# A change to a kernel

A Trainium2 kernel in raw Bass. Each change is traced through the code before it is run; then its result is given, and at the end why.

## The inputs

From the reference program:

~~~python
D_MODEL = 1024
BATCH = 1
SEQ = 512
DEPTH = 1
DEC_BATCH = 8
DEC_SEQ = 8
PAST_LEN = 1024
PAGE_SIZE = 128
GLA_HEADS = 4
GLA_DK = 64
GLA_DV = 128
GLA_GATE_RANK = 16
GLA_TAU = 16.0
GLA_CHUNK = 64
NSA_HEADS = 8
NSA_KV_HEADS = 2
NSA_GROUP = NSA_HEADS // NSA_KV_HEADS
NSA_HD = 64
CMP_LEN = 32
CMP_STRIDE = 16
SEL_BLOCK = 64
N_SEL = 8
WINDOW = 512
NSA_QBLOCK = 128
N_EXPERTS = 32
TOP_K = 4
D_EXPERT = 1024
SWIGLU_LIMIT = 7.0
SWIGLU_ALPHA = 1.702
MOE_BLOCK = 128
RMS_EPS = 1e-6
NEG_INF = -1e30
FORCE_SCORE = 1e4
GLA_QK_WIDTH = GLA_HEADS * GLA_DK
GLA_WIDTH = GLA_HEADS * GLA_DV
NSA_WIDTH = NSA_HEADS * NSA_HD
NSA_KV_WIDTH = 2 * NSA_KV_HEADS * NSA_HD
IN_SPLITS = (GLA_QK_WIDTH, GLA_QK_WIDTH, GLA_WIDTH, GLA_WIDTH, GLA_GATE_RANK,
             NSA_WIDTH, NSA_KV_WIDTH, NSA_KV_WIDTH, NSA_KV_WIDTH, 3 * NSA_HEADS)
D_IN = sum(IN_SPLITS)
MIX_WIDTH = GLA_WIDTH + NSA_WIDTH
kernel_name = "hymba_gla_nsa_moe_adaln_step"
~~~

The reference program's inputs, by name, type and shape:

~~~text
x_prompt: float32 [1, 512, 1024]
x_sample: float32 [8, 8, 1024]
c_prompt: float32 [1, 1024]
c_sample: float32 [8, 1024]
cache_cmp: float32 [1, 80, 128, 2, 2, 64]
cache_sel: float32 [1, 80, 128, 2, 2, 64]
state_win: float32 [1, 8, 512, 2, 2, 64]
state_gla: float32 [1, 8, 4, 64, 128]
page_table: int32 [8, 8]
w_ada: float32 [1, 1024, 6144]
b_ada: float32 [1, 6144]
g_mix: float32 [1, 1024]
g_ffn: float32 [1, 1024]
w_in: float32 [1, 1024, 2856]
w_a2: float32 [1, 16, 256]
b_a: float32 [1, 256]
g_gla: float32 [1, 128]
phi_pe: float32 [1, 2, 32, 64]
phi_w: float32 [1, 2, 2048, 64]
w_out: float32 [1, 1024, 1024]
w_router: float32 [1, 1024, 32]
b_router: float32 [1, 32]
w_gate: float32 [1, 32, 1024, 1024]
b_gate: float32 [1, 32, 1024]
w_up: float32 [1, 32, 1024, 1024]
b_up: float32 [1, 32, 1024]
w_down: float32 [1, 32, 1024, 1024]
b_down: float32 [1, 32, 1024]
g_final: float32 [1024]
~~~

## The kernel

This version passes the check below. Parts that the changes do not touch are left out, as marked.

~~~python
from contextlib import ExitStack
import numpy as np
import concourse.bass as bass
from concourse import mybir
F32 = mybir.dt.float32
F32R = mybir.dt.float32r
BF16 = mybir.dt.bfloat16
I32 = mybir.dt.int32
U32 = mybir.dt.uint32
ALU = mybir.AluOpType
ACT = mybir.ActivationFunctionType
AX = mybir.AxisListType
P = 128
D = 1024
KT = D // P
SEQ = 512
NSEQ, TS = 8, 8
NTOK = SEQ + NSEQ * TS
TILES = [(t * P, P) for t in range(SEQ // P)] + [(SEQ, NSEQ * TS)]
NT = len(TILES)
ST = NT - 1
PAST, PAGE = 1024, 128
GH, DK, DV, GRANK, CHUNK = 4, 64, 128, 16, 64
KVH, GRP, HD = 2, 4, 64
NE, TOPK, DE = 32, 4, 1024
# ... lines 26 to 44 left out
def constants():
    p = np.arange(P)[:, None]
    cols, parts, at = {}, [], 0
# ... lines 48 to 81 left out
CONST_COLS, CONST_ARRAY, N_CONST_A, N_CONST_B = constants()
class Core:
    def __init__(self, nc, ctx, io):
        self.nc, self.ctx, self.io = nc, ctx, io
        self.arena_at = (nc.sbuf_base + 31) // 32 * 32
        self.arena = ctx.enter_context(nc.sbuf_tensor("arena", [P, ARENA], F32))
        self.psum = ctx.enter_context(nc.psum_tensor("banks", [P, 8, 512], F32))
        self.top = 0
        self.sems, self.carried = [], []
    def sem(self, name, carry=False):
        s = self.nc.alloc_semaphore(name=name)
        (self.carried if carry else self.sems).append(s)
        return s
# ... lines 95 to 100 left out
    def take(self, words):
        at = self.top
        self.top += (words + 7) // 8 * 8
        return self.arena[:, at:at + words]
    def const(self, name):
        at, n = CONST_COLS[name]
        return self.consts[:, at:at + n]
class Stack:
    def __init__(self, core, at, end, tensor=None):
        self.tensor, self.at, self.end = core.arena if tensor is None else tensor, at, end
    def take(self, words):
        at = self.at
        self.at += (words + 7) // 8 * 8
        assert self.at <= self.end, (self.at, self.end)
        return self.tensor[:, at:at + words]
def linker(engine, sem, count=None):
    count = [0] if count is None else count
    def link(ins):
        count[0] += 1
        ins.then_inc(sem, 1)
        engine.wait_ge(sem, count[0])
    return link
def bcast(ap, dim, n):
    shape = list(ap.shape)
    return ap.unsqueeze(dim).to_broadcast(shape[:dim] + [n] + shape[dim:])
def project(core):
    nc, io, ps = core.nc, core.io, core.psum
    mod, proj, x, consts = core.mod, core.proj, core.x, core.consts
    ident = core.const("ident")
    own = Stack(core, core.z0, ARENA)
    CH = KT * CW
# ... lines 132 to 164 left out
    C_PS, ADA, XT = 0, 1, 4
    s_const, s_c, s_x, s_b, s_g = (core.sem(n) for n in ("const_in", "c_in", "x_in", "b_ada_in", "g_mix_in"))
# ... lines 167 to 179 left out
    core.s_const = s_const
    core.mod_d = nc.dram_tensor("modulation", [9, 6 * D], F32).ap()
    core.s_modout = core.sem("mod_out", carry=True)
    with nc.Block() as block:
        @block.sync
        def _(sp):
# ... lines 186 to 201 left out
            for t, (t0, n) in enumerate(TILES):
                src = io["x_prompt"][0, t0:t0 + n, :] if t < ST else io["x_sample"].rearrange("b t d -> (b t) d")
# ... lines 204 to 270 left out
        def _(dve):
# ... lines 272 to 311 left out
            for n in range(4):
                rows = slice(64 * (n % 2), 64 * (n % 2) + 64)
                src = ps[rows, XT + n, 0:KT * 9].rearrange("p (k s) -> p k s", k=KT)
# ... lines 315 to 339 left out
            def upper(n):
# ... lines 341 to 449 left out
def gla(core):
    nc, io, ps = core.nc, core.io, core.psum
    proj, feat, mix = core.proj, core.feat, core.mix
    ident = core.const("ident")
    own = Stack(core, core.z0, core.z1 - 2 * DV - NSEQ * 2 * DV)
    CH = SEQ // CHUNK
# ... lines 456 to 458 left out
    kt = own.take(NT * 256).rearrange("p (t n) -> p t n", t=NT)
# ... lines 460 to 474 left out
    s_zero, s_ga, s_gac = (core.sem(n) for n in ("gla_zeroed", "gate_rank_ps", "gate_rank_copied"))
# ... lines 476 to 483 left out
    core.s_kvout = core.sem("kv_stored", carry=True)
    core.n_kvout = 0
# ... lines 486 to 488 left out
    KEYS = [(4, 0, 0), (4, 1, 0), (6, 0, 1), (6, 1, 1), (5, 0, 2)]
    def keys_at(t):
        bank, i, _ = KEYS[t]
        return ps[:, bank, 256 * i:256 * i + 256].rearrange("p (j n) -> p j n", j=2)
    def att_at(t, e):
        bank, i = (e + 2 * (t // 2), t % 2) if t < ST else (4 + e, 0)
        n = TILES[t][1]
        return ps[0:n, bank, 256 * i:256 * i + 2 * n].rearrange("p (j n) -> p j n", j=2)
    def kt_at(t):
        bank, i = (6 + t // 2, t % 2) if t < ST else (4, 0)
        return ps[0:TILES[t][1], bank, 256 * i:256 * i + 256]
    def update_at(c):
        bank = (6 if c < CH // 2 else 0) + c % 2
        i = c % (CH // 2) // 2
        return ps[:, bank, 256 * i:256 * i + 256].rearrange("p (j v) -> p j v", j=2)
    def update_b_at(b):
        bank = (6 if b < NSEQ // 2 else 0) + b % (NSEQ // 2) // 2
        return ps[:, bank, 256 * (b % 2):256 * (b % 2) + 256].rearrange("p (j v) -> p j v", j=2)
    def out_at(t, e):
        bank, i = (2 + 2 * (t // 2) + e, t % 2) if t < ST else (4 + e, 0)
        return ps[0:TILES[t][1], bank, 256 * i:256 * i + 256].rearrange("p (j v) -> p j v", j=2)
    half = [slice(0, 64), slice(64, 128)]
    with nc.Block() as block:
# ... lines 512 to 563 left out
        def _(pe):
            for t, (t0, n) in enumerate(TILES):
                at = ps[0:GRANK, 6, t0:t0 + n] if t < ST else ps[0:GRANK, 7, 0:n]
# ... lines 567 to 729 left out
        def _(dve):
# ... lines 731 to 736 left out
            def move_keys(t0, n, count):
                bank = KEYS[t0][0]
# ... lines 739 to 790 left out
            def masked(t, m, count):
                dve.wait_ge(s_atp, count)
                n = TILES[t][1]
                for e in range(2):
                    if t < ST:
                        dst, src = att[:, e, t:t + 2], ps[:, e + t, :].rearrange("p (t j n) -> p t j n", t=2, j=2)
                        dst, src = dst.rearrange("p t j n -> p (t j) n"), src.rearrange("p t j n -> p (t j) n")
                        rep = 4
                    else:
                        dst, src, rep = att[0:n, e, t, :, 0:n], att_at(t, e), 2
# ... lines 801 to 820 left out
            def sum_of_squares(t0, n, rows, osb, count):
                dve.wait_ge(s_osb, osb)
                if count > 1:
                    dve.wait_ge(s_ssq, count - 1)
# ... lines 825 to 827 left out
                dve.wait_ge(s_sq, count)
                dve.reduce_sum(r4[0:rows, 0, t0:t0 + n, :], q.rearrange("p t (h v) -> p t h v", h=GH), AX.X).then_inc(s_ssq, 1)
            def decay_states():
                d = dec[:, :, 8:16].rearrange("p j b -> p b j")
                dve.tensor_tensor(ss, ss, bcast(d, 3, DV), ALU.mult).then_inc(s_dec, 1)
# ... lines 833 to 839 left out
            dve.wait_ge(s_zero, 4)
            sum_of_squares(ST, 1, 64, 2, 1)
            dve.wait_ge(s_dec, 1)
            for i in range(2):
                bank = (6, 0)[i]
# ... lines 845 to 851 left out
NTILE = NSEQ * PAST // (2 * PAGE)
SUBS = PAST // GAPS
def page_buffers(core):
    own = Stack(core, 0, core.z_consts)
    core.phi = own.take(2 * GAPS * P).rearrange("p (c l n) -> p c l n", c=2, l=GAPS)
    early = own.take(SLOTS // 2 * 512).rearrange("p (u n) -> p u n", u=SLOTS // 2)
    core.pages = [early[:, i, :] for i in range(SLOTS // 2)]
    core.pe_in = own.take(P)
    core.page_no = own.take(64).bitcast(I32)
    core.r4 = own.take(2 * GH * NT).rearrange("p (a t h) -> p a t h", a=2, t=NT)
    core.s_phi, core.s_pageno = (core.sem(n, carry=True) for n in ("phi_in", "page_numbers_in"))
    core.s_page = [[core.sem(f"page_in{i}_{u}", carry=True) for u in range(2)] for i in range(SLOTS)]
# ... lines 864 to 870 left out
def compress(core):
    nc, io, ps = core.nc, core.io, core.psum
    proj, ident = core.proj, core.const("ident")
    own = Stack(core, core.z0, core.z1)
    NB = NCMP_S
    core.kc = own.take((NSEQ + 1) * NB).rearrange("p (s n) -> p s n", n=NB)
    core.vc = own.take((NSEQ + 1) * P).rearrange("p (s n) -> p s n", n=P)
    kc, vc = core.kc, core.vc
    core.z_att = own.at
    phi, pe_in = core.phi, core.pe_in
    late = own.take(SLOTS // 2 * 512).rearrange("p (u n) -> p u n", u=SLOTS // 2)
    core.pages = pages = core.pages + [late[:, i, :] for i in range(SLOTS // 2)]
# ... lines 883 to 899 left out
    def evacuate(eng, n, copy):
        kind, i = ROUNDS[n]
        src = ps[:, n % 4, :]
# ... lines 903 to 907 left out
        if kind == "tile":
# ... lines 909 to 911 left out
            at = (i % (NTILE // 2)) * n0
# ... lines 913 to 920 left out
    with nc.Block() as block:
# ... lines 922 to 984 left out
        def _(act):
            def copy(o, s):
                return act.activation(o, s, ACT.Copy)
            def move_half(half):
                n = subs(half)
                for g in range(4):
# ... lines 991 to 995 left out
                    act.activation(part[to, c, 0:n], ps[of, 4 + g, 0:n], ACT.Copy).then_inc(s_part, 1)
            def finish(half):
                for c, dst in enumerate((kc, vT)):
# ... lines 999 to 1004 left out
                    act.activation(out, blocks, ACT.Identity, bias=pe_bias).then_inc(s_vt if c else s_kc, 1)
                    if half == 0:
                        act.activation(dst[:, NSEQ, 0:NCMP_P], whole[:, 0, c, SUB_P:SUB_P + NCMP_P], ACT.Identity,
                                       bias=pe_bias).then_inc(s_vt if c else s_kc, 1)
# ... lines 1009 to 1026 left out
        def _(dve):
# ... lines 1028 to 1035 left out
            def finish_mix(t):
# ... lines 1037 to 1039 left out
                dve.tensor_tensor(o4, o4, bcast(r4[0:n, 1, t, :], 2, DV), ALU.mult).then_inc(s_norm, 1)
                dve.wait_ge(s_norm, t + 1)
                dve.tensor_tensor(o, o, mix[0:n, t, 512:1024], ALU.mult)
            for n in range(1, FIRST, 2):
# ... lines 1044 to 1047 left out
                if n == 5:
                    dve.wait_ge(s_sq, 1)
                    dve.reduce_sum(r4[:, 0, ST - 2:ST, :], sq.rearrange("p t (h v) -> p t h v", h=GH), AX.X).then_inc(s_ssq, 1)
# ... lines 1051 to 1062 left out
def past_buffers(core):
    core.z_past = core.z1 - 4 * PAST // PAGE * 256 - 64
    top = Stack(core, core.z_past, core.z1)
    core.table = top.take(64).bitcast(I32)
    core.sel = top.take(4 * PAST // PAGE * 256).rearrange("p (u k n) -> p u k n", u=4, k=PAST // PAGE)
    core.win = core.proj[:, 0:ST, 0:SEQ // P * 256].rearrange("p u (k n) -> p u k n", k=SEQ // P)
    core.s_table = core.sem("table2_in", carry=True)
    more = core.feat.rearrange("p i n -> p (i n)")[:, GQF * NTOK:GQF * NTOK + 2 * SEQ // P * 256]
    core.more_win = more.rearrange("p (u k n) -> p u k n", u=2, k=SEQ // P)
    core.s_sel = [core.sem(f"sel_in{i}", carry=True) for i in range(HELD)]
    core.s_win = [core.sem(f"old_win_in{i}", carry=True) for i in range(HELD)]
# ... lines 1074 to 1091 left out
def prompt_attention(core):
    nc, io, ps = core.nc, core.io, core.psum
    proj, feat, mix, ident, kc, vc = core.proj, core.feat, core.mix, core.const("ident"), core.kc, core.vc
    past_buffers(core)
    own = Stack(core, core.z_att, core.z_past)
    core.gates = own.take(NT * 24).rearrange("p (t n) -> p t n", t=NT)
    core.identb = own.take(P // 2).bitcast(BF16)
    core.maskb = own.take((P + 256 + 8 + 8 * NCMP_P) // 2).bitcast(BF16)
    core.z_samp = own.at
# ... lines 1101 to 1116 left out
    s_zero, s_prep, s_ge = core.sem("prompt_kzc_zeroed"), core.sem("prompt_prep"), core.sem("gates_exp")
# ... lines 1118 to 1138 left out
    with nc.Block() as block:
        @block.gpsimd
        def _(pool):
            for h in range(KVH):
                rows = slice(64 * (1 - h), 64 * (1 - h) + 64)
                pool.memset(kzc[rows, h * NCMP_P:(h + 1) * NCMP_P], 0.0).then_inc(s_zero, 1)
# ... lines 1145 to 1155 left out
        def _(act):
# ... lines 1157 to 1166 left out
            def exps(u, b):
                nk = keys_of(u)
                act.wait_ge(s_m[b], u + 1)
                for h in range(KVH):
                    i = 2 + 2 * b + h
                    last = act.activation(pp[:, u % 2, b, h, 0:nk], ps[:, 2 * b + h, 0:nk], ACT.Exp, scale=SC,
                                          bias=mx[:, u % 2, i:i + 1], accum_out=su[:, u % 2, i:i + 1])
# ... lines 1174 to 1191 left out
        def _(dve):
            link = linker(dve, s_dve)
            dve.wait_ge(s_zero, 2)
# ... lines 1195 to 1198 left out
            at = 0
# ... lines 1200 to 1234 left out
            def finish(u):
# ... lines 1236 to 1238 left out
                dve.tensor_tensor(tmp, o, bcast(co[:, u % 2, :], 2, HD), ALU.mult).then_inc(s_ou, 1)
# ... lines 1240 to 1350 left out
def sample_attention(core):
    nc, io, ps = core.nc, core.io, core.psum
    proj, feat, mix, ident, kc, vc = core.proj, core.feat, core.mix, core.const("ident"), core.kc, core.vc
    gates, identb, maskb = core.gates, core.identb, core.maskb
    own = Stack(core, core.z_samp, core.z1 - 4 * PAST // PAGE * 256 - 64)
# ... lines 1356 to 1375 left out
    core.nsa_d = nsa_d = nc.dram_tensor("nsa_rows", [KVH, GRP, NSEQ, TS, HD], F32).ap()
# ... lines 1377 to 1386 left out
    s_zero, s_q, s_gd, s_gr = (core.sem(n) for n in ("qs_zeroed", "qs_ready", "gates_out", "gate_rows_in"))
# ... lines 1388 to 1391 left out
    s_ms, s_mw, s_es, s_ew = (core.sem(n) for n in ("sel_max", "win_max", "sel_exp", "win_exp"))
    s_pv, s_res = (core.sem(n) for n in ("pv_ps", "res_ready"))
    core.s_rout = s_rout = [core.sem(f"res_out{u}", carry=True) for u in range(2)]
    s_dve = core.sem("dve_p5")
    def evacuate(eng, n, copy):
        kind, i, r = rounds[n]
        src = ps[:, T0 + n % 3, :]
# ... lines 1399 to 1409 left out
    with nc.Block() as block:
# ... lines 1411 to 1429 left out
        def _(pool):
            pool.memset(qs, 0.0).then_inc(s_zero, 1)
            pool.memset(pc, 0.0).then_inc(s_zero, 1)
# ... lines 1433 to 1439 left out
        def _(act):
# ... lines 1441 to 1452 left out
            def exps(i):
                act.wait_ge(s_mw, i + 1)
                w, s = ws[i % 2], ss[i % 2]
                act.activation(w, w, ACT.Exp, scale=SC, bias=mx[:, i, 1:2], accum_out=su[:, i, 1:2]).then_inc(s_ew, 1)
                act.wait_ge(s_ms, i + 1)
                act.activation(s, s, ACT.Exp, scale=SC, bias=mx[:, i, 0:1], accum_out=su[:, i, 0:1]).then_inc(s_es, 1)
# ... lines 1459 to 1461 left out
            act.wait_ge(s_zero, 2)
            for i in range(NU):
                last = act.activation(pc[:, i, 0:NCMP_S], ps[:, O, CMP + i * NCMP_S:CMP + (i + 1) * NCMP_S], ACT.Exp, scale=SC,
                                      bias=mxc[:, i:i + 1], accum_out=suc[:, i:i + 1])
# ... lines 1466 to 1479 left out
        def _(dve):
# ... lines 1481 to 1488 left out
            def masked(i):
# ... lines 1490 to 1498 left out
                dve.tensor_tensor(s[:, 0:PAST].rearrange("p (k n) -> p k n", k=NBLK_S),
                                  ps[:, A:A + 2, :].rearrange("p a n -> p (a n)").rearrange("p (k n) -> p k n", k=NBLK_S),
                                  bcast(bm[:, i, :], 2, 64), ALU.add).then_inc(s_taken, 1)
# ... lines 1502 to 1504 left out
            dve.wait_ge(s_zero, 2)
# ... lines 1506 to 1537 left out
            for i in range(NU):
# ... lines 1539 to 1543 left out
                dve.wait_ge(s_ew, i + 1)
# ... lines 1545 to 1560 left out
        def _(pe):
# ... lines 1562 to 1570 left out
            def keys(i):
                for r in range(6):
# ... lines 1573 to 1580 left out
                    for k in range(4):
                        src = past_page(core, b, 4 * q + k)[:, 0:P] if q < 2 else past_window(core, b)[:, k, 0:P]
# ... lines 1583 to 1596 left out
            def turn_weights(i):
                for r in range(4):
                    n = number[("p", i, r)]
                    if r == 0:
                        pe.wait_ge(s_es, i + 1)
                        pe.wait_ge(s_ew, i + 1)
# ... lines 1603 to 1657 left out
def routing_tables(core):
    words = 3 * 512
    own = Stack(core, 0, words, core.named("routing", core.z_consts - words, words))
    core.xg = own.take(D)
    core.row_of, core.weight_of = own.take(NSLOT).bitcast(I32), own.take(NSLOT)
    core.tokens, core.none = own.take(1).bitcast(I32), own.take(1).bitcast(I32)
    core.blocks = own.take(NSLOT + 5).bitcast(I32)
    core.eye, core.unit = own.take(P), own.take(1)
    core.s_xg = core.sem("rows_gathered", carry=True)
def write_table(core, dve, link, k0, k1, bank):
    src = core.psum[:, bank, 0:2 * (k1 - k0)].rearrange("p (w k) -> p w k", w=2)
# ... lines 1669 to 1683 left out
def gather_rows(core, pool):
    pool.indirect_dma_start(core.xg, None, core.h2_d, bass.IndirectOffsetOnAxis(ap=core.tokens.bitcast(U32), axis=0),
                            bounds_check=NTOK - 1, oob_is_err=False).then_inc(core.s_xg, 16)
def output_and_router(core):
    nc, io, ps = core.nc, core.io, core.psum
    x, mix, ident = core.x, core.mix, core.const("ident")
    routing_tables(core)
    own = Stack(core, core.pf, core.z1)
    core.gate2 = own.take(2 * D).rearrange("p (w n) -> p w n", w=2)
    core.z_moe = own.at
# ... lines 1694 to 1696 left out
    core.w, core.mats, core.s_w = expert_weights(core)
    late = Stack(core, core.z_late, ARENA - N_SPLIT)
    core.at_row = at_row = late.take(NT * TOPK * P).rearrange("p (t j r) -> p t j r", t=NT, j=TOPK)
    core.at_over = at_over = late.take(NT * TOPK * 2 * OVER).rearrange("p (t j w k) -> p t j w k", t=NT, j=TOPK, w=2)
    core.tabf = late.take(NSLOT)
    core.oh = oh = late.take(NT * TOPK * NE).rearrange("p (t j e) -> p t j e", t=NT, j=TOPK)
    core.starts = late.take(NT * TOPK * NE).rearrange("p (t j e) -> p t j e", t=NT, j=TOPK)
    core.wn, core.over, core.one4, core.first, core.oidx = (
        late.take(NT * TOPK).rearrange("p (t j) -> p t j", t=NT) for _ in range(5))
    core.ostart, core.token, core.slots = late.take(NE), late.take(NT), late.take(OVER)
    wn, over, ostart = core.wn, core.over, core.ostart
    own.end = core.z_late
    wt = own.take(NT * TOPK).rearrange("p (t j) -> p t j", t=NT)
    wr = own.take(KT * NE).rearrange("p (k n) -> p k n", k=KT)
    gffn, br, junk = own.take(D), own.take(NE), own.take(D)
    h2 = own.take(2 * D).rearrange("p (u n) -> p u n", u=2)
    own = Stack(core, late.at, core.z1)
# ... lines 1714 to 1718 left out
    i8 = own.take(NT * 8).bitcast(U32).rearrange("p (t e) -> p t e", t=NT)
    i8f = own.take(NT * TOPK).rearrange("p (t e) -> p t e", t=NT)
    nv0, wsum = own.take(NT), own.take(NT)
# ... lines 1722 to 1728 stand in the diff
    ek = own.take(NSLOT + 5)
    dummy = own.take(1)
# ... lines 1731 to 1754 stand in the diff
            w_out = io["w_out"].rearrange("a (p k) n -> (a p) k n", k=KT)
            for a, sem in ((0, s_wo), (KT // 2, s_half)):
                sp.dma_start(wout[:, a:a + KT // 2, :], w_out[:, a:a + KT // 2, :]).then_inc(sem, 16)
# ... lines 1758 to 1762 left out
            for t, (t0, n) in enumerate(TILES):
                src = io["x_prompt"][0, t0:t0 + n, :] if t < ST else io["x_sample"].rearrange("b t d -> (b t) d")
                sp.dma_start(x[0:n, t, :], src).then_inc(s_x, 16)
# ... lines 1766 to 1770 left out
            for s in range(NSEQ):
                rows = slice(TS * s, TS * s + TS)
                sp.dma_start(ex[rows, 1, :, :].rearrange("p v n -> p (v n)"),
                             core.mod_d[1 + s:2 + s, 2 * D:5 * D].to_broadcast([TS, 3 * D])).then_inc(s_exps, 16)
                sp.dma_start(gate2[rows, 1, :], core.mod_d[1 + s:2 + s, 5 * D:6 * D].to_broadcast([TS, D])
# ... lines 1776 to 1786 stand in the diff
                if t == ST:
                    sp.wait_ge(s_yp, NT)
                    for i in range(LANDING):
# ... lines 1790 to 1803 stand in the diff
                    link(pool.tensor_copy(bparts[0:NE, a, :], b))
                    link(pool.tensor_tensor(b, b, bparts[0:NE, a, :], ALU.subtract))
                else:
                    pool.tensor_copy(bparts[0:NE, a, :], b).then_inc(s_bp, 1)
            pool.wait_ge(s_bp, 1)
            pool.dma_start(core.bias_d, bparts[0:NE, :, :]).then_inc(s_bo, 16)
            pool.wait_ge(s_first, 2)
            pool.wait_ge(s_tab, 1)
            pool.tensor_tensor(core.tokens, core.row_of[:, 0:1], core.none, ALU.add).then_inc(s_first, 1)
            pool.wait_ge(s_first, 3)
            for u in range(2):
                pool.wait_ge(s_h2o[u], 16 * ((NT + 1 - u) // 2))
            gather_rows(core, pool)
            pool.wait_ge(s_bo, 16)
        @block.tensor
        def _(pe):
            def to_feature_major(src, n, bank):
                v = src.rearrange("s (p k) -> s k p", k=KT)
                for kt in range(KT):
                    last = pe.transpose(ps[:, bank + kt // 4, (kt % 4) * n:(kt % 4) * n + n], v[:, kt, :], ident[0:n, 0:n])
# ... lines 1824 to 1851 left out
            def turn_rows(t):
                n = TILES[t][1]
                pe.wait_ge(s_h, t + 1)
                to_feature_major(h2[0:n, t % 2, :], n, 0).then_inc(s_htp, 1)
            def route(t):
                t0, n = TILES[t]
                pe.wait_ge(s_ht, t + 1)
                pe.wait_ge(s_rt, 32)
                if t >= 1:
                    pe.wait_ge(s_lg, t)
# ... lines 1862 to 1865 left out
            def ranks(t):
                m = TILES[t][1] if t < NT else P
                if t < NT:
                    pe.wait_ge(s_ohr, t + 1)
                if t == 0:
                    pe.wait_ge(s_wb, 1)
# ... lines 1872 to 1874 left out
                if t < NT:
                    terms.append((beforeb[0:m, 0:m], t))
                for i, (w, q) in enumerate(terms):
# ... lines 1878 to 1883 stand in the diff
                for j in range(TOPK):
                    last = pe.matmul(ps[:, 6, 0:2 * NE], at_row[0:n, t, j, :], at_exp[0:n, t, j].rearrange("p w e -> p (w e)"),
                                     start=(t == 0 and j == 0), stop=(t == NT - 1 and j == TOPK - 1))
# ... lines 1887 to 1897 left out
            pe.wait_ge(s_res, NT - 1)
            table(0)
            table(1)
# ... lines 1901 to 1911 stand in the diff
            for t, (t0, n) in enumerate(TILES):
                act.wait_ge(s_mt, t + 1)
                act.activation(mixT[:, 0:4, t0:t0 + n], ps[:, 2 * (t % 2), 0:4 * n].rearrange("p (k n) -> p k n", k=4),
                               ACT.Copy).then_inc(s_mta, 1)
            def preload():
                link(act.activation(dummy, core.const("one"), ACT.Ln))
            def rows_T(t):
                n = TILES[t][1]
                act.wait_ge(s_htp, t + 1)
                act.activation(h2T[:, :, 0:n].rearrange("p (a k) n -> p a k n", a=2),
                               ps[:, 0:2, 0:4 * n].rearrange("p a (k n) -> p a k n", k=4), ACT.Copy).then_inc(s_ht, 1)
            def weights(t):
                n = TILES[t][1]
                act.wait_ge(s_nv, t + 1)
                act.activation(wt[0:n, t, :], v8[0:n, t, 0:TOPK], ACT.Exp, bias=nv0[0:n, t:t + 1],
                               accum_out=wsum[0:n, t:t + 1]).then_inc(s_ew, 1)
            preload()
            for t, (t0, n) in enumerate(TILES):
                if t == ST:
                    act.wait_ge(s_yp, NT)
                    act.activation(junk[0:n, 512:1024], ps[64:64 + n, 4, :], ACT.Copy).then_inc(s_upper, 1)
# ... lines 1933 to 1936 left out
                link(act.activation(stat[0:n, NT + t:NT + t + 1], stat[0:n, t:t + 1], ACT.Ln,
                                    scale=1.0 / D, bias=core.const("eps")[0:n, :]))
                act.activation(stat[0:n, NT + t:NT + t + 1], stat[0:n, NT + t:NT + t + 1], ACT.Exp,
                               scale=-0.5).then_inc(s_rs, 1)
                if t >= 1:
# ... lines 1942 to 1949 stand in the diff
            link(dve.memset(ones, 1.0))
            dve.tensor_copy(beforeb, core.const("before"))
            dve.tensor_copy(onesb, bcast(core.const("one")[:, 0], 1, P)).then_inc(s_wb, 1)
            dve.tensor_copy(ek[:, 0:NE], core.const("iota_e"))
            dve.tensor_copy(core.eye, ident)
# ... lines 1955 to 1957 left out
            for m in (rank, wn, oh, over):
# ... lines 1959 to 1963 left out
            for t, (t0, n) in enumerate(TILES):
# ... lines 1965 to 1970 left out
            def choose(t):
                n = TILES[t][1]
                dve.wait_ge(s_lp, t + 1)
                dve.tensor_tensor(lg[0:n, t, :], ps[0:n, 2, 0:NE], br[0:n, :], ALU.add).then_inc(s_lg, 1)
                dve.wait_ge(s_lg, t + 1)
                link(dve.max(v8[0:n, t, :], lg[0:n, t, :]))
                dve.tensor_scalar(nv0[0:n, t:t + 1], v8[0:n, t, 0:1], -1.0, None, ALU.mult).then_inc(s_nv, 1)
                link(dve.max_index(i8[0:n, t, :], v8[0:n, t, :], lg[0:n, t, :]))
                link(dve.tensor_copy(i8f[0:n, t, :], i8[0:n, t, 0:TOPK]))
                link(dve.tensor_tensor(oh[0:n, t], bcast(core.const("iota_e")[0:n, :], 1, TOPK), bcast(i8f[0:n, t, :], 2, NE),
                                       ALU.is_equal))
                with nc.allow_low_precision(reason="sums of 0 and 1 that are 0 or 1"):
                    dve.tensor_reduce(selb[0:n, t, :], oh[0:n, t, :, :].rearrange("p j e -> p e j"), AX.X, ALU.add
                                      ).then_inc(s_ohr, 1)
            def shares(t):
# ... lines 1986 to 1992 stand in the diff
                dve.tensor_tensor(pick[0:n], oh[0:n, t], bcast(ps[0:n, 3, t * NE:(t + 1) * NE], 1, TOPK), ALU.mult
                                  ).then_inc(s_took, 1)
                dve.wait_ge(s_took, t + 1)
                link(dve.tensor_reduce(rank[0:n, t, :], pick[0:n], AX.X, ALU.add))
            def place(t):
# ... lines 1998 to 2001 left out
                for b in range(2, -(-NTOK // BLK)):
                    link(dve.scalar_tensor_tensor(over[0:n, t, :], r, float(b * BLK), over[0:n, t, :], ALU.is_ge, ALU.add))
                dve.tensor_scalar(tok4[0:n], low4[0:n], core.const("token")[0:n, t:t + 1], None, ALU.mult)
                dve.tensor_tensor(wt4[0:n], low4[0:n], wn[0:n, t, :], ALU.mult)
                link(dve.scalar_tensor_tensor(r, over[0:n, t, :], float(-BLK), r, ALU.mult, ALU.add))
                dve.tensor_tensor(at_exp[0:n, t, :, 0, :], oh[0:n, t], bcast(tok4[0:n], 2, NE), ALU.mult)
                dve.tensor_tensor(at_exp[0:n, t, :, 1, :], oh[0:n, t], bcast(wt4[0:n], 2, NE), ALU.mult)
                dve.tensor_tensor(at_row[0:n, t], bcast(core.const("iota_p")[0:n, :], 1, TOPK), bcast(r, 2, P), ALU.is_equal
                                  ).then_inc(s_place, 1)
            for t, (t0, n) in enumerate(TILES):
# ... lines 2012 to 2017 left out
                if t >= 2:
                    dve.wait_ge(s_h2o[t % 2], 16 * (t // 2))
# ... lines 2020 to 2045 left out
            dve.wait_ge(s_tb, 1)
            write_table(core, dve, link, 0, NE, 6).then_inc(s_tab, 1)
            dve.wait_ge(s_rk, NT + 1)
# ... lines 2049 to 2063 left out
def is_zero(n):
    return isinstance(n, int) and n == 0
# ... lines 2066 to 2068 left out
def expert_weights(core):
    words = ARENA - N_SPLIT - core.z_moe
    core.moe = Stack(core, 0, words, core.named("expert_buffers", core.z_moe, words))
    w = core.moe.take(LANDING * QK * D).rearrange("p (s k n) -> p s k n", s=LANDING, k=QK)
    core.moe.end = LANDING * QK * D + 5 * D
    core.z_late = core.z_moe + core.moe.end
    mats = [core.io[n].rearrange("a e (p k) n -> (a e) p k n", k=KT) for n in ("w_gate", "w_up", "w_down")]
    return w, mats, [core.sem(f"w_in{i}", carry=True) for i in range(LANDING)]
# ... lines 2077 to 2080 left out
RING_Q = 4
def experts(core):
    nc, ps = core.nc, core.psum
    blocks = core.blocks
    n_split = N_SPLIT
    split = core.named("split", ARENA - N_SPLIT, N_SPLIT)
    high, rest = [split[:, i * RING_Q * QK * D:(i + 1) * RING_Q * QK * D].rearrange("p (s k n) -> p s k n", s=RING_Q, k=QK)
                  for i in range(2)]
    xh, xl, ah, al = (split[:, n_split - (4 - i) * KT * P:n_split - (3 - i) * KT * P] for i in range(4))
# ... lines 2090 to 2103 stand in the diff
        "ones_ready", "weights_taken", "xT_ps", "xT_rounded", "xT_split"))
    s_g, s_u, s_sig, s_a, s_atp, s_ah, s_at = (core.sem(n) for n in (
        "gate_read", "up_read", "sigmoid", "act_ready", "aT_ps", "aT_rounded", "aT_split"))
    s_y, s_yo, s_t = core.sem("down_read"), core.sem("rows_added"), core.sem("swiglu_part")
    s_tok = core.sem("tokens_taken")
    s_ob, s_tab, s_dve = core.sem("overflow_ps"), core.sem("overflow_table"), core.sem("dve_p7")
    s_over = core.sem("overflow_placed")
    dve_count = [0]
# ... lines 2112 to 2118 stand in the diff
        quarter = j + (0 if prev is None else 8)
        number = j if prev is None else first_of(prev) + j
        return w[:, quarter % LANDING], quarter, number
# ... lines 2122 to 2124 left out
    with nc.Block() as block:
        @block.sync
        def _(sp):
            def expert(k):
                return sp.value_load(blocks[0:1, bass.ds(k, 1)], min_val=0, max_val=NE - 1)
            def biases(m, e, used):
                if used is not None:
# ... lines 2132 to 2138 stand in the diff
                for q in range(4):
                    sp.wait_ge(s_rest, 12 * prev + c + q + 9 - LANDING)
                    load_quarter(core, sp, e, m, q, (8 + c + q) % LANDING)
            e = expert(0)
            biases(0, e, None)
            biases(1, e, None)
            for q in range(2, 4):
# ... lines 2146 to 2162 stand in the diff
            with sp.Fori(2, nb) as k:
# ... lines 2164 to 2170 stand in the diff
        @block.gpsimd
        def _(pool):
            nb, nb1, nb2, nb3 = used_blocks(pool)
            def take_waits(sem, n):
                if not is_zero(n):
# ... lines 2176 to 2184 left out
            def take_row(n, done):
                if not is_zero(done):
                    pool.wait_ge(s_yo, 16 * done)
                pool.tensor_tensor(row_out, core.row_of[:, bass.ds(done, 1)], none, ALU.add).then_inc(s_rowo, 1)
                pool.tensor_tensor(weight_out, core.weight_of[:, bass.ds(done, 1)], none.bitcast(F32), ALU.add).then_inc(s_rowo, 1)
            def add_rows(n, done):
                pool.wait_ge(s_rowo, 2 * n)
                pool.wait_ge(s_y, n)
                take_waits(s_sum[1], done)
                pool.indirect_dma_start(core.ffn_d, bass.IndirectOffsetOnAxis(ap=row_out.bitcast(U32), axis=0), y, None,
                                        bounds_check=NTOK - 1, oob_is_err=False, compute_op=ALU.add).then_inc(s_yo, 16)
# ... lines 2196 to 2199 left out
            pool.wait_ge(s_tab, 1)
# ... lines 2201 to 2204 left out
            for n, done in ((nb2, nb3), (nb1, nb2), (nb, nb1)):
                take_row(n, done)
                add_rows(n, done)
        @block.tensor
        def _(pe):
            def start_with_bias(m, n, bank):
# ... lines 2211 to 2217 stand in the diff
                    pe.wait_ge(s_rest, before + q + 1)
                    for i in range(QK):
                        kt = QK * q + i
                        hi = [high[:, j % RING_Q, i, c * 512:(c + 1) * 512] for c in range(2)]
                        lo = [rest[:, j % RING_Q, i, c * 512:(c + 1) * 512] for c in range(2)]
                        terms = [(xs[0], hi[0], 0), (xs[0], hi[1], 1), (xs[0], lo[0], 0), (xs[0], lo[1], 1),
# ... lines 2224 to 2230 stand in the diff
                for kt in range(KT):
                    last = pe.transpose(ps[:, TB + kt // 4, (kt % 4) * P:(kt % 4 + 1) * P], v[:, kt, :], ident)
                last.then_inc(sem, 1)
            def gate(k, before):
                pe.wait_ge(s_xt, k + 1)
                if not is_zero(k):
# ... lines 2237 to 2254 left out
            def down(n, done, before):
                pe.wait_ge(s_at, n)
                if is_zero(done):
# ... lines 2258 to 2264 stand in the diff
            nb, nb1, nb2, _ = used_blocks(pe)
            gate(0, 0)
            up(0, 4)
            turn_rows(1, first=True)
            def overflow():
                pe.wait_ge(s_over, 1)
                for t, (t0, n) in enumerate(TILES):
                    for j in range(TOPK):
                        last = pe.matmul(ps[:, DB, 0:2 * OVER], core.at_row[0:n, t, j, :],
                                         core.at_over[0:n, t, j].rearrange("p w k -> p (w k)"),
                                         start=(t == 0 and j == 0), stop=(t == NT - 1 and j == TOPK - 1))
                last.then_inc(s_ob, 1)
            def step(k, prev, last=False):
                gate(k, first_of(prev))
                if is_zero(prev):
                    overflow()
                turn_act(k)
                up(k, first_of(prev) + 4)
                if not last:
                    turn_rows(k + 1)
                down(k, prev, first_of(prev) + 8)
# ... lines 2286 to 2291 left out
            down(nb, nb1, first_of(nb1))
        @block.scalar
        def _(act):
            def high_part(j, prev):
                v, quarter, number = landed(j, prev)
                act.wait_ge(s_w[quarter % LANDING], 16 * (quarter // LANDING + 1) + (0 if prev is None else 32 * prev))
                if not (prev is None and j < RING_Q):
                    act.wait_ge(s_used, number - (RING_Q - 1))
                act.activation(high[:, j % RING_Q].bitcast(F32R), v, ACT.Copy).then_inc(s_high, 1)
            def rounded(dst, sem):
                act.activation(dst.bitcast(F32R), ps[:, TB:TB + 2, :].rearrange("p b n -> p (b n)"), ACT.Copy).then_inc(sem, 1)
# ... lines 2303 to 2308 left out
            def sigmoid(k):
                act.wait_ge(s_g, k + 1)
                act.activation(s, g, ACT.Sigmoid, scale=ALPHA).then_inc(s_sig, 1)
# ... lines 2312 to 2318 stand in the diff
            high_part(0, None)
            rows_T(0)
            for j in range(1, 6):
                high_part(j, None)
            nb, nb1, nb2, _ = used_blocks(act)
# ... lines 2324 to 2331 left out
            def step(k, prev, last=False):
                for j in range(4, 8):
                    high_part(j, prev)
                sigmoid(k)
                acts_T(k)
                for j in range(8, 12):
                    high_part(j, prev)
# ... lines 2339 to 2351 left out
        def _(dve):
            nb, nb1, nb2, _ = used_blocks(dve)
            dve.memset(ones, 1.0).then_inc(s_ones, 1)
# ... lines 2355 to 2358 left out
            def rest_T(hi, lo, sem, n, out):
                dve.wait_ge(sem, n)
                dve.tensor_tensor(lo.bitcast(F32R), ps[:, TB:TB + 2, :].rearrange("p b n -> p (b n)"), hi, ALU.subtract).then_inc(out, 1)
# ... lines 2362 to 2392 left out
            def step(k, prev, last=False):
                at = first_of(prev)
# ... lines 2395 to 2397 left out
                if is_zero(prev):
                    dve.wait_ge(s_ob, 1)
                    write_table(core, dve, linker(dve, s_dve, dve_count), NE, NSLOT, DB).then_inc(s_tab, 1)
# ... lines 2401 to 2416 left out
def sums_buffers(core):
    core.f = Stack(core, core.z_late, ARENA - N_SPLIT).take(NT * D).rearrange("p (t d) -> p t d", t=NT)
    core.s_f = [core.sem(f"sums_in{t}", carry=True) for t in range(NT)]
def combine(core):
    nc, io = core.nc, core.io
    x, gate2 = core.x, core.gate2
    own = Stack(core, ARENA - N_SPLIT, ARENA)
# ... lines 2424 to 2478 left out
def build(nc, io, stages=None):
    with ExitStack() as ctx:
        core = Core(nc, ctx, io)
        core.x = core.take(NT * D).rearrange("p (t d) -> p t d", t=NT)
        core.mod = core.take(3 * 512).rearrange("p (b n) -> p b n", b=3)
        core.z_consts = core.top
        core.consts = core.take(N_CONST_A + N_CONST_B)
        core.pf = core.top
        core.proj_flat = core.take(NT * DIN)
        core.proj = core.proj_flat.rearrange("p (t n) -> p t n", t=NT)
        core.z0, core.z1 = core.top, core.top + ZONE
        mixed = Stack(core, core.z1, ARENA)
        core.mix = mixed.take(NT * D).rearrange("p (t d) -> p t d", t=NT)
        core.feat = mixed.take(NF * NTOK).rearrange("p (i n) -> p i n", i=NF)
# ... lines 2493 to 2495 left out
def kernel(**inputs):
# ... lines 2497 to 2499 left out
    arrays, io = {}, {}
    for name in INPUTS:
        a = np.ascontiguousarray(inputs[name])
        arrays["in_" + name] = a
        io[name] = nc.dram_tensor("in_" + name, a.shape, mybir.dt.from_np(a.dtype), kind="ExternalInput").ap()
    arrays["consts"] = CONST_ARRAY
    io["consts"] = nc.dram_tensor("consts", CONST_ARRAY.shape, F32, kind="ExternalInput").ap()
    for i, shape in enumerate(OUTPUTS):
        io[f"out_{i}"] = nc.dram_tensor(f"out_{i}", shape, F32, kind="ExternalOutput").ap()
# ... lines 2509 to 2511 left out
~~~

## The check

Each version is built for the chip and then run in the instruction-level simulator with its race detector on. The run must end, and the outputs must be finite and agree with the reference within bounds. A version can fail by a data race, a semaphore race, a deadlock, NaN or inf, wrong values, a read of memory that it has not written, or a refusal by the build. The simulator fills memory that was never written with NaN and refuses most reads of bytes that still belong to an earlier tile.

## Change 1, to the kernel above

~~~diff
--- before.py
+++ after.py
@@ -1722,7 +1722,7 @@
     selb = own.take(NT * NE // 2).bitcast(BF16).rearrange("p (t e) -> p t e", t=NT)
     beforeb, onesb = own.take(P // 2).bitcast(BF16), own.take(P // 2).bitcast(BF16)
     cnt, nover, oend, ones = (own.take(NE) for _ in range(4))
-    pick = own.take(TOPK * NE).rearrange("p (j e) -> p j e", j=TOPK)
+    pick, share = (own.take(TOPK * NE).rearrange("p (j e) -> p j e", j=TOPK) for _ in range(2))
     rank = own.take(NT * TOPK).rearrange("p (t j) -> p t j", t=NT)
     low4, tok4, wt4 = (own.take(TOPK) for _ in range(3))
     cmpk = own.take(OVER * NE).rearrange("p (k e) -> p k e", e=NE)
@@ -1731,24 +1731,30 @@
     placed = Stack(core, core.z1, core.z1 + NT * D)
     at_exp = placed.take(NT * TOPK * 2 * NE).rearrange("p (t j w e) -> p t j w e", t=NT, j=TOPK, w=2)
     upper = Stack(core, core.z1 + NT * D, ARENA)
-    b32 = placed.take(3 * D)
-    zero = upper.take(D)
-    bparts = upper.take(3 * 3 * D // 2).bitcast(BF16).rearrange("p (a n) -> p a n", a=3)
+    b32 = placed.take(2 * D)
+    bparts = upper.take(3 * 2 * D // 2).bitcast(BF16).rearrange("p (a n) -> p a n", a=3)
+    bdown = upper.take(D)
+    expw = upper.take(NT * NE).rearrange("p (t e) -> p t e", t=NT)
+    expwT = upper.take(NTOK)
+    begin = [placed.take(D), upper.take(D), h2[:, 1, :]]
     core.h2_d = nc.dram_tensor("h2_rows", [NTOK, D], F32).ap()
     core.ffn_d = nc.dram_tensor("ffn_rows", [NTOK, D], F32).ap()
-    core.bias_d = nc.dram_tensor("bias_parts", [NE, 3, 3 * D], BF16).ap()
+    core.bias_d = nc.dram_tensor("bias_parts", [NE, 3, 2 * D], BF16).ap()
     (s_w, s_wo, s_b, s_rt, s_exp, s_exps, s_exd, s_mt, s_mta, s_mtd, s_yp, s_res, s_rs, s_h, s_hd, s_hd1, s_htp, s_ht, s_lp,
-     s_lg, s_nv, s_ew, s_ohr, s_rk, s_place, s_tb, s_tab, s_bp, s_bo, s_wb, s_zero, s_zo) = (core.sem(n) for n in (
+     s_lg, s_nv, s_ew, s_ohr, s_rk, s_place, s_tb, s_tab, s_bp, s_bo, s_wb, s_bd) = (core.sem(n) for n in (
          "g_ffn_in", "w_out_in", "biases_in", "router_in", "prompt_mod_in", "sample_mod_in", "scales_ready", "mixT_ps",
          "mixT_by_act", "mixT_by_dve", "y_ps", "residual", "rstd2_ready", "h2_ready", "h2_out0", "h2_out1", "h2T_ps",
          "h2T_ready", "logits_ps", "logits_ready", "neg_max", "weights_exp", "chosen", "ranks_ps", "placed",
-         "table_ps", "table_ready", "bias_parts", "bias_out", "bf16_consts", "zero_ready", "zeros_out"))
+         "table_ps", "table_ready", "bias_parts", "bias_out", "bf16_consts", "down_bias_in"))
     s_dve, s_act, s_pool = core.sem("dve_p6"), core.sem("act_p6"), core.sem("pool_p6")
     s_x, s_first = core.sem("x_again_in"), core.sem("first_rows_ready")
     s_h2o = [s_hd, s_hd1]
     s_took = core.sem("ranks_read")
     s_half, s_back = core.sem("w_out_rest_in"), core.sem("nsa_in")
     s_upper = core.sem("samples_second_half")
+    s_expw, s_expwT, s_expwa = (core.sem(n) for n in ("expert_weights", "expert_weights_turned", "expert_weights_copied"))
+    s_bg, s_bga, s_bgo = core.sem("begin_ps"), core.sem("begin_read"), [core.sem(f"begin_out{u}") for u in range(2)]
+    core.s_begun = core.sem("last_begin_out", carry=True)
     with nc.Block() as block:
         @block.sync
         def _(sp):
@@ -1776,11 +1782,9 @@
                              ).then_inc(s_exps, 16)
             sp.wait_ge(s_mta, NT)
             sp.wait_ge(s_mtd, NT)
-            for i, name in enumerate(("b_gate", "b_up", "b_down")):
+            sp.dma_start(bdown[0:NE, :], io["b_down"][0]).then_inc(s_bd, 16)
+            for i, name in enumerate(("b_gate", "b_up")):
                 sp.dma_start(b32[0:NE, i * D:(i + 1) * D], io[name][0]).then_inc(s_b, 16)
-            sp.wait_ge(s_zero, 1)
-            for t0, n in TILES:
-                sp.dma_start(core.ffn_d[t0:t0 + n, :], zero[0:n, :]).then_inc(s_zo, 16)
             for t, (t0, n) in enumerate(TILES):
                 sp.wait_ge(s_h, t + 1)
                 sp.dma_start(core.h2_d[t0:t0 + n, :], h2[0:n, t % 2, :]).then_inc(s_h2o[t % 2], 16)
@@ -1790,14 +1794,20 @@
                         load_quarter(core, sp, 0, i // 4, i % 4, i)
             for u in range(2):
                 sp.wait_ge(s_h2o[u], 16 * ((NT + 1 - u) // 2))
-            sp.wait_ge(s_zo, 16 * NT)
+            for t, (t0, n) in enumerate(TILES):
+                sp.wait_ge(s_bga, t + 1)
+                if t < ST:
+                    sp.dma_start(core.ffn_d[t0:t0 + n, :], begin[t % 2][0:n, :]).then_inc(s_bgo[t % 2], 16)
+                else:
+                    sp.dma_start(core.ffn_d[t0:t0 + n, :], begin[2][0:n, :]).then_inc(core.s_begun, 16)
+            for u in range(2):
+                sp.wait_ge(s_bgo[u], 16 * ST // 2)
         @block.gpsimd
         def _(pool):
             link = linker(pool, s_pool)
-            pool.memset(zero, 0.0).then_inc(s_zero, 1)
             pool.memset(core.none, 0).then_inc(s_first, 1)
             pool.memset(core.xg, 0.0).then_inc(s_first, 1)
-            pool.wait_ge(s_b, 48)
+            pool.wait_ge(s_b, 32)
             b = b32[0:NE, :]
             for a in range(3):
                 if a < 2:
@@ -1878,6 +1888,24 @@
                     last = pe.matmul(ps[0:m, 3 if t < NT else 7, t * NE:(t + 1) * NE], w, selb[0:TILES[q][1], q, :],
                                      start=(i == 0), stop=(i == len(terms) - 1))
                 last.then_inc(s_rk, 1)
+            def turn_shares(tiles):
+                pe.wait_ge(s_expw, tiles[-1] + 1)
+                for t in tiles:
+                    n = TILES[t][1]
+                    at = ps[0:NE, 7, t * P:t * P + n] if t < ST else ps[0:NE, 2, 0:n]
+                    last = pe.transpose(at, expw[0:n, t, :], ident[0:n, 0:n])
+                last.then_inc(s_expwT, 1)
+            def begin_sums(t, bank):
+                t0, n = TILES[t]
+                pe.wait_ge(s_expwa, 2 if t == ST else 1)
+                if t == 0:
+                    pe.wait_ge(s_bd, 16)
+                if t >= 2:
+                    pe.wait_ge(s_bga, t - 1)
+                for c in range(2):
+                    last = pe.matmul(ps[0:n, bank + c, :], expwT[0:NE, t0:t0 + n], bdown[0:NE, c * 512:(c + 1) * 512],
+                                     start=True, stop=True)
+                last.then_inc(s_bg, 1)
             def table(t):
                 n = TILES[t][1]
                 pe.wait_ge(s_place, t + 1)
@@ -1901,11 +1929,19 @@
             ranks(NT - 2)
             table(2)
             turn_rows(NT - 1)
+            turn_shares(range(ST))
             route(NT - 1)
+            begin_sums(0, 4)
+            pe.wait_ge(s_ht, NT)
+            begin_sums(1, 0)
             table(NT - 2)
             ranks(NT - 1)
             ranks(NT)
+            begin_sums(2, 4)
+            begin_sums(3, 0)
+            turn_shares(range(ST, NT))
             table(NT - 1).then_inc(s_tb, 1)
+            begin_sums(ST, 4)
         @block.scalar
         def _(act):
             link = linker(act, s_act)
@@ -1942,8 +1978,26 @@
                     weights(t - 1)
                 if t < NT - 1:
                     preload()
+            def copy_shares(t0, n, src, count):
+                act.wait_ge(s_expwT, count)
+                act.activation(expwT[0:NE, t0:t0 + n], src, ACT.Copy).then_inc(s_expwa, 1)
+            def begin_read(t):
+                n = TILES[t][1]
+                bank = 4 - 4 * (t % 2)
+                act.wait_ge(s_bg, t + 1)
+                if 2 <= t < ST:
+                    act.wait_ge(s_bgo[t % 2], 16)
+                if t == ST:
+                    act.wait_ge(s_h2o[1], 16 * (NT // 2))
+                act.activation(begin[t % 2 if t < ST else 2][0:n, :], ps[0:n, bank:bank + 2, :].rearrange("p b n -> p (b n)"),
+                               ACT.Copy).then_inc(s_bga, 1)
             rows_T(NT - 1)
+            copy_shares(0, SEQ, ps[0:NE, 7, :], 1)
             weights(NT - 1)
+            for t in range(ST):
+                begin_read(t)
+            copy_shares(SEQ, NTOK - SEQ, ps[0:NE, 2, 0:NTOK - SEQ], 2)
+            begin_read(ST)
         @block.vector
         def _(dve):
             link = linker(dve, s_dve)
@@ -1986,7 +2040,9 @@
                 n = TILES[t][1]
                 dve.wait_ge(s_ew, t + 1)
                 link(dve.reciprocal(wsum[0:n, t:t + 1], wsum[0:n, t:t + 1]))
-                dve.tensor_scalar(wn[0:n, t, :], wt[0:n, t, :], wsum[0:n, t:t + 1], None, ALU.mult)
+                link(dve.tensor_scalar(wn[0:n, t, :], wt[0:n, t, :], wsum[0:n, t:t + 1], None, ALU.mult))
+                link(dve.tensor_tensor(share[0:n], oh[0:n, t], bcast(wn[0:n, t, :], 2, NE), ALU.mult))
+                dve.tensor_reduce(expw[0:n, t, :], share[0:n].rearrange("p j e -> p e j"), AX.X, ALU.add).then_inc(s_expw, 1)
             def take_rank(t):
                 n = TILES[t][1]
                 dve.wait_ge(s_rk, t + 1)
@@ -2090,14 +2146,14 @@
     own = core.moe
     ident, one = core.eye, core.unit
     w, s_w = core.w, core.s_w
-    bias = own.take(2 * 512 // 2).bitcast(BF16).rearrange("p (m n) -> p m n", m=2)
+    bias = own.take(512 // 2).bitcast(BF16)
     ones = own.take(P // 2).bitcast(BF16)
     xg, tokens, none = core.xg, core.tokens, core.none
-    g, u, s, y = (own.take(D) for _ in range(4))
     sums = [own.take(1), own.take(1)]
     row_out, weight_out = own.take(1).bitcast(I32), own.take(1)
+    g, u, s, y = (own.take(D) for _ in range(4))
     GB, UB, DB, TB = 0, 2, 4, 6
-    s_bias = [core.sem(f"bias_in{i}") for i in range(3)]
+    s_bias = [core.sem(f"bias_in{i}") for i in range(2)]
     s_high, s_rest, s_used = (core.sem(n) for n in ("quarters_rounded", "quarters_split", "quarters_used"))
     s_xg = core.s_xg
     s_ones, s_rowo, s_xtp, s_xh, s_xt = (core.sem(n) for n in (
@@ -2112,7 +2168,7 @@
     sums_buffers(core)
     s_sum = [core.sem("gather_allowed"), core.sem("add_allowed")]
     def bias_row(m, c):
-        return 64 * (m % 2) + 32 * c
+        return 64 * m + 32 * c
     def first_of(prev):
         return 8 + 12 * prev
     def landed(j, prev):
@@ -2132,7 +2188,7 @@
                     sp.wait_ge(s_used, used)
                 for c in range(2):
                     r0 = bias_row(m, c)
-                    sp.dma_start(bias[r0:r0 + 3, m // 2, :],
+                    sp.dma_start(bias[r0:r0 + 3, :],
                                  core.bias_d[bass.ds(e, 1), :, m * D + c * 512:m * D + (c + 1) * 512]
                                  .rearrange("e a n -> (e a) n")).then_inc(s_bias[m], 16)
             def quarters(m, e, prev, c):
@@ -2146,17 +2202,14 @@
                 sp.wait_ge(s_rest, q - 1)
                 load_quarter(core, sp, e, 1, q, q - 2)
             def step(k, prev):
-                free = [12 * prev, 12 * prev, 12 * prev + 8]
-                if is_zero(prev):
-                    free = [1, 1, None]
+                free = 1 if is_zero(prev) else 12 * prev
                 e = expert(k)
-                biases(0, e, free[0])
-                biases(1, e, free[1])
+                biases(0, e, free)
+                biases(1, e, free)
                 quarters(0, e, prev, 0)
                 e = expert(k)
                 quarters(1, e, prev, 4)
                 e = expert(prev)
-                biases(2, e, free[2])
                 quarters(2, e, prev, 8)
             nb, nb1 = used_blocks(sp, 2)
             step(1, 0)
@@ -2164,7 +2217,6 @@
                 step(k, k - 1)
             e = expert(nb1)
             quarters(2, e, nb1, 0)
-            biases(2, e, first_of(nb1))
             sp.wait_ge(s_yo, 16 * nb)
             for t, (t0, n) in enumerate(TILES):
                 sp.dma_start(core.f[0:n, t, :], core.ffn_d[t0:t0 + n, :]).then_inc(core.s_f[t], 16)
@@ -2211,7 +2263,7 @@
                 pe.wait_ge(s_bias[m], 32 * n)
                 for c in range(2):
                     r0 = bias_row(m, c)
-                    pe.matmul(ps[:, bank + c, :], ones[r0:r0 + 3, :], bias[r0:r0 + 3, m // 2, :], start=True, stop=False)
+                    pe.matmul(ps[:, bank + c, :], ones[r0:r0 + 3, :], bias[r0:r0 + 3, :], start=True, stop=False)
             def product(m, xs, bank, before):
                 for q in range(4):
                     j = 4 * m + q
@@ -2224,7 +2276,8 @@
                                  (xs[1], hi[0], 0), (xs[1], hi[1], 1)]
                         for x, wt, c in terms:
                             last = pe.matmul(ps[:, bank + c, :], x[:, kt * P:(kt + 1) * P].bitcast(F32R), wt.bitcast(F32R),
-                                             start=False, stop=(kt == KT - 1 and x is xs[1]))
+                                             start=(m == 2 and kt == 0 and x is xs[0] and wt is hi[c]),
+                                             stop=(kt == KT - 1 and x is xs[1]))
                     last.then_inc(s_used, 1)
             def turn(src, sem):
                 v = src.rearrange("s (p k) -> s k p", k=KT)
@@ -2258,7 +2311,6 @@
                     pe.wait_ge(s_tab, 1)
                 else:
                     pe.wait_ge(s_y, done)
-                start_with_bias(2, n, DB)
                 product(2, (ah, al), DB, before)
             pe.wait_ge(s_ones, 1)
             turn_rows(0, first=True)
@@ -2312,7 +2364,9 @@
             def weigh(n, done, used):
                 act.wait_ge(s_used, used)
                 act.wait_ge(s_rowo, 2 * n)
-                if not is_zero(done):
+                if is_zero(done):
+                    act.wait_ge(core.s_begun, 16)
+                else:
                     act.wait_ge(s_yo, 16 * done)
                 act.activation(y, ps[:, DB:DB + 2, :].rearrange("p b n -> p (b n)"), ACT.Copy, scale=weight_out
                                ).then_inc(s_y, 1)
~~~

### Trace

**1. Diff inventory.**
- Buffers: `share` (128 words) is new. `b32` and `bparts` shrink to 2·D. `zero` goes. `bdown`, `expw`, `expwT` and three `begin` buffers arrive, the third being `h2[:, 1, :]`. `bias_d` is narrower.
- Semaphores: `s_zero, s_zo` become `s_bd`. New are `s_expw, s_expwT, s_expwa, s_bg, s_bga, s_bgo[2]` and carried `s_begun`.
- SP: `b_down` goes to `bdown`. Zero stores become five `begin` stores.
- Pool: the memset goes and the `s_b` wait is 32.
- PE: `turn_shares` (banks 7, 2) and `begin_sums` (banks 4-5, 0-1).
- ACT: `copy_shares`, `begin_read`. DVE: `shares` also builds `expw`.
- Experts: the down bias is removed, small buffers move ahead of `g`, `start=` is set on the down product, and `weigh` waits on `s_begun`.

**2. Arithmetic.** Old output was weight·(product + b_down). Now `expw` holds the weights by expert, `begin_sums` forms Σ w·b_down, and the scatter adds weight·product. The sum is equal. The matmul operands are fp32 with K = 32, both starting at partition 0, and N = 512 fills one bank. Legal.

**3. Tuple and counts.** Targets drop two and gain one; names do the same. `s_b` receives two DMAs, 32. `s_first` still gets its two memsets. `bias_d[..., m*D + c*512 ...]` with m ≤ 1 stays within 2·D. All agree.

**4. Bank 7.** `turn_shares(range(ST))` writes columns 0..511 on 32 partitions; `ranks(NT)` later writes columns 160..191. Could it overwrite before ACT copies? PE passes `begin_sums(0, 4)`, which waits `s_expwa` ≥ 1, before `ranks(NT)`. Closed. The table sum open in bank 6 is a different bank.

**5. Bank 2.** `turn_shares(range(ST, NT))` waits `s_expw` ≥ 5. That follows `choose(4)`, whose read of bank 2 was awaited through `s_lg`. Closed.

**6. Banks 4-5 and 0-1.** Tile 0 writes 4-5. The earlier ACT read of bank 4 (`junk`) precedes `copy_shares` on ACT, and `s_expwa` releases PE; DVE's residual reads precede the `s_h` ≥ 5 needed by `turn_rows(4)`. Tile 1 writes 0-1 after `pe.wait_ge(s_ht, NT)`, so `rows_T(4)` has read them. Tiles 2, 3, 4 wait `s_bga` ≥ 1, 2, 3, exactly the reads of tiles 0, 1, 2. ACT's `4 - 4 * (t % 2)` gives 4, 0, 4, 0, 4, matching PE's arguments.

**7. `begin` reuse.** `begin_read(2)` waits `s_bgo[0]` ≥ 16 and `begin_read(3)` waits `s_bgo[1]` ≥ 16. Can the second store fill the first count early? SP issues it only after `s_bga` ≥ 3 or 4, past those waits. The final wait is 16·4//2 = 32, two full DMAs each. `begin[2]` waits `s_h2o[1]` ≥ 32, the stores of tiles 1 and 3; PE's transpose of tile 3 is older than `s_htp` = 5, already awaited by ACT. Tile 4 uses `h2[:, 0]`.

**8. Deadlock at the end of PE.** ACT goes `rows_T(4)`, `copy_shares`, `weights(4)`, `begin_read(0..3)`, second copy, `begin_read(4)`. PE supplies `s_bg` 1 and 2 before `table(3)`. `begin_sums(2)` and `(3)` need ACT reads of tiles 0 and 1, available. `begin_read(2)` needs SP's store, after the h2 loop, which needs only `s_h` = 5 and `s_yp`. `turn_shares` for tile 4 needs `weights(4)`, issued before any `begin_read`. `table(4)` follows, and DVE waits `s_tb` only later. No cycle there.

**9. Deadlock at the first turn.** `turn_shares(range(ST))` needs `s_expw` = 4 before `route(4)`. Would DVE run `choose(4)` before `shares(3)`? That would hang. ACT issues `weights(3)` in its loop at t = 4, before the final `rows_T`, so `s_ew` = 4 is available. DVE's call order is in lines left out; no printed line shows the reversed order. This remains the main residual doubt.

**10. DVE edits.** The multiply giving `wn` is now linked, so `share` reads finished data. The share multiply is linked before the reduce. The next `share` write comes after the reduce in the strict FIFO, with linked waits on reciprocal and `wn` in front of it. `expw` is fp32, so low precision does not arise.

**11. Space.** `placed` uses 1280 + 2048 + 1024 = 4352 words of 5120, as before. `upper` goes from 1024 + 4608 = 5632 to 3072 + 1024 + 160 + 576 + 1024 = 5856 words. The size of `feat` is not printed; growth is small, as is the 128 words of `share`.

**12. `begin[2]` into the experts.** Its DMA may still be reading `h2[:, 1]` when the experts start. LANDING is 6 by the initial loads (quarters 6 and 7 go to slots 0 and 1), and QK is 2, so expert small buffers start 12288 words after `z_moe`. From there bias 256, ones 64, four small 8-word pieces: `g` at 352, `s` at 2400, `y` at 3424..4448. `h2[:, 1]` is 3384 words after the base of `wt`. If that base equalled 12288, 40 words of `s` would overlap. The base depends on left-out takes; `wout` (8192) and `mixT` (8·576 = 4608), if both are there, give 12800, placing `h2[:, 1]` at relative 3896..4920: only `y` overlaps, and the total of 17208 fits `z_late` at 17408. That also fits the move of `sums` and `row_out` ahead of `g`. ACT waits `s_begun` ≥ 16 before its first write of `y`. No printed line establishes a conflict.

**13. DRAM order.** Rows of tiles 0..3 are awaited by SP within the block. Tile 4 is awaited by ACT, then `s_y` releases the scatter-add in `add_rows`. A DMA's landing is its full count, per the Trainium skill's DMA page. The ordering holds.

**14. Down product.** `start` is true for kt = 0, x = `ah`, `wt is hi[c]`: the first matmul into each of banks 4 and 5, once each; `lo` terms and `al` terms are false. The PSUM page's rule, first matmul flagged and the rest not, is met. The removed `s_bias[2]` waits guarded only the bias rows; `s_at`, `s_tab` and `s_y` remain. Gate and up biases keep thresholds 1 and 12·prev, and rows 0, 32, 64, 96.

**15. Weighing.** Nothing printed fails. The riskiest access is the store from `h2[:, 1, :]` outliving its block, closed for `y` by `act.wait_ge(core.s_begun, 16)`. Remaining doubts are the unseen DVE order and unseen bases. The forecast is a pass.

Verdict before the run: it passes the check (chance of passing: 80 in 100).

### Result

The version passed the check. It also gave the right result on a Trainium2 chip.

## Why change 1 passed

A near version failed with a data race:

~~~text
PsumBankConflict: PSUM bank conflict (core 0): PE WRITE(banks) and the earlier DVE READ(banks) both use PSUM bank 3, partitions 0-31, and nothing orders them: the earlier instruction is DVE instruction #661 and engine PE is only synchronized with DVE instructions through #660.
Prior Instruction I-7799 : DVE TensorTensor wait:S[ranks_ps]>=4 out=[dt.float32@arena_set+40120:[[53200, 128], [1, 128]]] in=[dt.float32@arena_set+31240:[[53200, 128], [1, 128]], dt.float32@banks_set+1632:[[4096, 128], [0, 4], [1, 32]]] op=AluOpType.mult  update:S[ranks_read]++1
[cut]
~~~

From that version to this one:

~~~diff
--- before.py
+++ after.py
@@ -1893,10 +1893,10 @@
                 for t in tiles:
                     n = TILES[t][1]
-                    at = ps[0:NE, 2, P + t * P:P + t * P + n] if t < 3 else ps[0:NE, 3, P + t % 3 * P + 64:P + t % 3 * P + 64 + n]
+                    at = ps[0:NE, 7, t * P:t * P + n] if t < ST else ps[0:NE, 2, 0:n]
                     last = pe.transpose(at, expw[0:n, t, :], ident[0:n, 0:n])
                 last.then_inc(s_expwT, 1)
             def begin_sums(t, bank):
                 t0, n = TILES[t]
-                pe.wait_ge(s_expwa, 3 if t == ST else 2)
+                pe.wait_ge(s_expwa, 2 if t == ST else 1)
                 if t == 0:
                     pe.wait_ge(s_bd, 16)
@@ -1993,10 +1993,9 @@
                                ACT.Copy).then_inc(s_bga, 1)
             rows_T(NT - 1)
-            copy_shares(0, 3 * P, ps[0:NE, 2, P:4 * P], 1)
-            copy_shares(3 * P, P, ps[0:NE, 3, P + 64:2 * P + 64], 1)
+            copy_shares(0, SEQ, ps[0:NE, 7, :], 1)
             weights(NT - 1)
             for t in range(ST):
                 begin_read(t)
-            copy_shares(SEQ, NTOK - SEQ, ps[0:NE, 3, 2 * P + 64:3 * P], 2)
+            copy_shares(SEQ, NTOK - SEQ, ps[0:NE, 2, 0:NTOK - SEQ], 2)
             begin_read(ST)
         @block.vector
@@ -2151,7 +2150,7 @@
     ones = own.take(P // 2).bitcast(BF16)
     xg, tokens, none = core.xg, core.tokens, core.none
-    g, u, s, y = (own.take(D) for _ in range(4))
     sums = [own.take(1), own.take(1)]
     row_out, weight_out = own.take(1).bitcast(I32), own.take(1)
+    g, u, s, y = (own.take(D) for _ in range(4))
     GB, UB, DB, TB = 0, 2, 4, 6
     s_bias = [core.sem(f"bias_in{i}") for i in range(2)]
~~~

The easiest place to break is where `turn_shares` puts its transposes. In `turn_shares` PE waits only `pe.wait_ge(s_expw, tiles[-1] + 1)`, and that wait orders it behind the DVE reduction that builds `expw`, not behind later DVE work.

The near version put tile 3 at `ps[0:NE, 3, ...]`. Bank 3 also holds the ranks. The message's read offset 1632 is 3·512 + 96, column 96 of bank 3. Together with `S[ranks_ps]>=4` and `S[ranks_read]`, this is the multiply of `take_rank(3)`. The message orders PE only through DVE #660, while #661 still reads bank 3. Disjoint columns do not help: the message and the Trainium skill's PSUM page both decide by bank and partitions, and the page calls such an overlap a hardware error. The near version on a chip: not run.

Here `at = ps[0:NE, 7, t * P:t * P + n] if t < ST else ps[0:NE, 2, 0:n]` leaves bank 3 alone. Bank 7 is next written by `ranks(NT)`, after `begin_sums(0, 4)` has waited `s_expwa` ≥ 1, which ACT's single copy of bank 7 raises. Bank 2's last logits read, in `choose(4)`, precedes the fifth `s_expw` increment. The chip run was right too.

The trace in hindsight. The forecast was right. Steps 4 and 5 bear on it: they close the later write of bank 7 by `ranks(NT)` with the `s_expwa` wait, and bank 2 with `s_expw` ≥ 5 following `choose(4)`.

Step 9 rested on the left-out DVE call order. The pass settles that `shares(3)` does not wait behind `choose(4)`, and the near message fits `shares(3)` coming before `take_rank(3)`. Step 12 guessed the base from unseen takes (`wout`, `mixT`). The pass shows no conflict there but does not confirm the value 12800. Step 11 left the end of `upper` open, and the build accepted it.

To carry over. When a new PE write is placed in free columns of a PSUM bank that another engine still reads, check that PE's wait covers that engine's last read of the whole bank and quadrant, not merely the instruction that produced the new operand.
